# A change to a kernel

A Trainium2 kernel in raw Bass. Each change is traced through the code before it is run; then its result is given, and at the end why.

## The inputs

From the reference program:

~~~python
D_MODEL = 1024
BATCH = 1
SEQ = 256
DEPTH = 2
CHUNK = 64
N_MIXERS = 2
D_FF = 256 * ((8 * D_MODEL // 3 + 255) // 256)
RMS_EPS = 1e-6
L2_EPS = 1e-6
SC_WIDTH = 3
GDN_HEAD_DIM = 128
GDN_K_HEADS = D_MODEL // 128
GDN_V_HEADS = 2 * GDN_K_HEADS
GDN_KEY_DIM = GDN_K_HEADS * GDN_HEAD_DIM
GDN_VAL_DIM = GDN_V_HEADS * GDN_HEAD_DIM
GDN_CONV_WIDTH = 4
GDN_CONV_DIM = 2 * GDN_KEY_DIM + GDN_VAL_DIM
GDN_IN_DIM = GDN_CONV_DIM + GDN_VAL_DIM + 2 * GDN_V_HEADS
N_SC_LAYERS = (DEPTH + 1) // 2
N_GDN_LAYERS = DEPTH // 2
N_NORMS = 6
DEPTH_2 = 1
NSA_HEADS = 8
NSA_KV_HEADS = 2
NSA_HEAD_DIM = 64
NSA_GROUP = NSA_HEADS // NSA_KV_HEADS
NSA_WIDTH = NSA_HEADS * NSA_HEAD_DIM
CMP_BLOCK = 32
CMP_STRIDE = 16
SLC_BLOCK = 64
SLC_TOPK = 16
WINDOW = 512
Q_BLOCK = 128
FORCE_SCORE = 1e4
NEG_INF = -1e30
RWKV_HEADS = 8
RWKV_HEAD_DIM = 64
RWKV_WIDTH = RWKV_HEADS * RWKV_HEAD_DIM
DECAY_RANK = 64
ICLR_RANK = 64
VRES_RANK = 32
GATE_RANK = 128
LNX_EPS = 1e-5 * RWKV_HEAD_DIM
EPS = 1e-6
def setup_inputs(seed=0):
    out = dict(first_inputs(seed))
    for name, value in second_inputs(seed + 1).items():
        if name != "x":
            out[name + "_2"] = value
    return out
def setup_inputs(seed=0):
    import zlib
    import numpy as np
    out = dict(_drawn_inputs(seed))
    spreads = {}
    factors = {'gdn_dt_bias': 53.976,
     'gdn_norm_w': 4.634,
     'qk_gain_2': 8.0,
     'cmp_pe_2': 7.28,
     'rwkv_w_up_2': 4.495,
     'rwkv_k_k_2': 34.162,
     'rwkv_k_a_2': 3.441,
     'rwkv_ln_w_2': 3.864,
     'rwkv_ln_b_2': 23.71,
     'gdn_a_log': 8.0}
    for name, (base, spread) in spreads.items():
        noise = np.random.default_rng([zlib.crc32(name.encode()), seed]).standard_normal(out[name].shape)
        drawn = base * np.exp(spread * noise) if base else spread * noise
        out[name] = __import__('jax').numpy.asarray(drawn.astype(out[name].dtype))
    for name, factor in factors.items():
        out[name] = (out[name] * factor).astype(out[name].dtype)
    return out
~~~

## The kernel

This version passes the check below. Parts that the changes do not touch are left out, as marked.

~~~python
from contextlib import ExitStack
import numpy as np
import concourse.bass as bass
from concourse import mybir
F32 = mybir.dt.float32
F32R = mybir.dt.float32r
ALU = mybir.AluOpType
ACT = mybir.ActivationFunctionType
AX = mybir.AxisListType
P = 128
SEQ = 256
TB = SEQ // P
D = 1024
DC = D // P
D_FF = 2816
FC = D_FF // P
EPS = 1e-6
HEAD = 128
KH, VH = 8, 16
CONV = 4096
ROWS = 2
RAWS, HIGHS = 10, 6
AHEAD = HIGHS - 1
GW = 512
# ... lines 25 to 49 left out
        at = off
# ... lines 51 to 74 left out
    for name, at, n in (("low", 1536, 256), ("k", 512, 512), ("r", 0, 512), ("v", 1024, 512)):
# ... lines 76 to 155 left out
def build(nc, ins, out, stages):
    groups = weight_groups(ins)
    groups = [g for g in groups if g[0].rsplit("_", 1)[0] in stages or g[0] in stages]
    tiles = []
    tiles_of = [[] for _ in groups]
# ... lines 161 to 165 left out
    half_first = {"sc_out": (0, 4, 8), "mix_out": (0, 4, 8), "gdn_out": (0, 8, 12, 16)}
    for gi, g in enumerate(groups):
# ... lines 168 to 179 left out
    first = {}
    for gi, g in enumerate(groups):
        first.setdefault(g[0], gi)
    width = [len(g[2]) * g[3] for g in groups]
    ctx = ExitStack()
    with ctx:
        def sb(name, shape, dt=F32):
            return ctx.enter_context(nc.sbuf_tensor(name, shape, dt))
        def at(name, shape, off, dt=F32):
            return nc.alloc_sbuf_tensor_at(name, shape, dt, offset=off)
        def sem(name):
            return ctx.enter_context(nc.semaphore(name))
        raw_at = (nc.sbuf_base + 31) // 32 * 32
# ... lines 193 to 200 stand in the diff
        hl = at("hl", [P, FC, SEQ], slab_at + FC * SEQ * 4, F32R)
        res = sb("res", [P, TB, D])
        work_at = nc.sbuf_base
        work = sb("work", [P, TB, D])
        gain_at = nc.sbuf_base
        gain = [sb(f"gain{i}", [P, D]) for i in range(2)]
        ident = sb("ident", [P, P])
# ... lines 208 to 216 left out
        gate_s = [[sb(f"gate_s{i}{t}", [P, 256]) for t in range(TB)] for i in range(2)]
        prod = [[sb(f"prod{i}{t}", [P, GW]) for t in range(TB)] for i in range(2)]
        ssq = sb("ssq", [P, TB, 2])
        msq = sb("msq", [P, TB])
        rstd = sb("rstd", [P, TB])
# ... lines 222 to 227 stand in the diff
        for b, part in enumerate(vec_rows):
            r = 0
            for name, _, n in part:
                col[name] = (b, r)
                r += n
        def vcol(name, i):
# ... lines 234 to 249 stand in the diff
        res_in = [[sem(f"res_in{t}{h}") for h in range(2)] for t in range(TB)]
        gain_in = [sem(f"gain_in{i}") for i in range(2)]
# ... lines 252 to 254 left out
        vec_tr = sem("vec_tr")
        vec_ready = sem("vec_ready")
        pre_sq = sem("pre_sq")
        pre_ms = sem("pre_ms")
        pre_rstd = sem("pre_rstd")
# ... lines 260 to 265 left out
        silu_ready = sem("silu_ready")
# ... lines 267 to 269 left out
        conv_half = sem("conv_half")
# ... lines 271 to 276 stand in the diff
        stage_rows = [arena[:, b * P:(b + 1) * P] for b in range(5)]
        class Carve:
            def __init__(self, start, size):
                self.at, self.end = start, start + size
            def __call__(self, name, shape, dt=F32):
                t = at(name, [P] + shape, self.at, dt)
                self.at += 4 * int(np.prod(shape))
                assert self.at <= self.end, name
# ... lines 285 to 311 stand in the diff
        def wait_used(eng, t):
            gi, k0, kn = tiles[t]
            if k0 + kn == groups[gi][4]:
                eng.wait_ge(acc_ready[1], gi + 1)
            else:
                eng.wait_ge(used, early[t + 1])
        def load(sp, t):
            gi, k0, kn = tiles[t]
            n = width[gi]
            _, w, cols, piece, _ = groups[gi]
            if t >= RAWS:
                wait_used(sp, t - RAWS)
# ... lines 324 to 337 left out
        def high_to(act, last):
            while split["high"] <= min(last, len(tiles) - 1):
                t = split["high"]
                gi, _, kn = tiles[t]
                n = kn * width[gi]
                act.wait_ge(landed[t % RAWS], 32 * (t // RAWS + 1))
                if t >= HIGHS:
                    wait_used(act, t - HIGHS)
                nc.scalar.activation(high[t % HIGHS][:, 0:n], raw[t % RAWS][:, 0:n], ACT.Copy).then_inc(high_ready, 1)
                split["high"] += 1
        def low_to(dve, last):
            while split["low"] <= min(last, len(tiles) - 1):
                t = split["low"]
                gi, _, kn = tiles[t]
                n = kn * width[gi]
                dve.wait_ge(high_ready, t + 1)
                nc.vector.tensor_tensor(low[t % RAWS][:, 0:n], raw[t % RAWS][:, 0:n],
                                high[t % HIGHS][:, 0:n].bitcast(F32), ALU.subtract).then_inc(low_ready, 1)
                split["low"] += 1
        def stream_act(act, gi):
            high_to(act, tiles_of[gi][-1] + AHEAD)
        def stream_dve(dve, gi):
            low_to(dve, tiles_of[gi][-1] + AHEAD)
        def tile_products(pe, t, tb, xa, xb, before=None):
            gi, k0, kn = tiles[t]
            n, k = width[gi], groups[gi][4]
            if tb == 0:
# ... lines 365 to 370 stand in the diff
                    before(k0 + kk, tb)
                wh = high[t % HIGHS][:, kk * n:(kk + 1) * n]
                wl = low[t % RAWS][:, kk * n:(kk + 1) * n]
                a, b = (x(k0 + kk, tb) if callable(x) else x[:, k0 + kk, tb * P:(tb + 1) * P] for x in (xa, xb))
# ... lines 375 to 377 left out
            if k0 + kn == k:
                mm.then_inc(acc_ready[tb], 1)
            elif tb == 1:
                mm.then_inc(used, 1)
        def products(pe, gi, xa, xb, before=None, at_=None, then=None, at2=None, then2=None):
            for i, t in enumerate(tiles_of[gi]):
                if then is not None and i == at_:
                    then()
                if then2 is not None and i == at2:
# ... lines 387 to 392 stand in the diff
            for tb in range(TB):
                for i, t in enumerate(ts):
# ... lines 395 to 403 left out
        def last_products(pe, gi, s, xa, xb, before=None, then={}, skip=0):
            body, tail = tail_of(gi)
            for i, t in enumerate(body):
                if i < skip:
                    continue
                if i in then:
                    then[i]()
                for tb in range(TB):
                    tile_products(pe, t, tb, xa, xb, before)
            for t in tail:
                tile_products(pe, t, 0, xa, xb, before)
            for i, t in enumerate(tail):
                if s is not None and i >= len(tail) - 2:
                    turn_x(pe, s, 0, i - len(tail) + 2)
                tile_products(pe, t, 1, xa, xb, before)
        def free_unit(pe, u):
            if u >= 2:
                pe.wait_ge(tr_free[u % 2], u // 2)
        def keep_clock(pe, count, bank=aux[1]):
# ... lines 423 to 434 left out
        def x_high(act, s, tb, hs=range(2)):
# ... lines 436 to 442 left out
        def x_low(dve, s, tb, hs=range(2)):
# ... lines 444 to 451 left out
        def wait_x(pe, s):
            def before(k, tb):
# ... lines 454 to 476 left out
        def branch_square(act, s, c, tb):
            act.wait_ge(acc_ready[tb], s.out + c + 1)
            nc.scalar.activation(prod[c][tb][:, :], at_acc(s.out + c, tb)[:, :], ACT.Square, scale=D ** -0.5 / s.factor,
                                 accum_out=ssq[:, tb, c:c + 1]).then_inc(post_sq[tb], 1)
        def branch_copy(act, s, c, tb):
            act.wait_ge(acc_ready[tb], s.out + c + 1)
            nc.scalar.activation(work[:, tb, c * GW:(c + 1) * GW], at_acc(s.out + c, tb)[:, :],
                                 ACT.Copy).then_inc(left(s.out + c, tb), 1)
        def branch_gain(dve, s, c, tb):
            dve.wait_ge(post_sq[tb], 2 * s.norm + c + 1)
            dve.wait_ge(gain_in[s.norm % 2], 16 * (s.norm // 2 + 1))
            nc.vector.tensor_tensor(work[:, tb, c * GW:(c + 1) * GW], at_acc(s.out + c, tb)[:, :],
                                    gain[s.norm % 2][:, c * GW:(c + 1) * GW], ALU.mult).then_inc(left(s.out + c, tb), 1)
# ... lines 490 to 496 stand in the diff
                branch_gain(dve, s, 1, tb)
                dve.wait_ge(post_rstd, TB * s.norm + tb + 1)
            for c in range(2):
                if s.last:
                    dve.wait_ge(acc_ready[tb], s.out + c + 1)
                    h = res[:, tb, c * GW:(c + 1) * GW]
                    nc.vector.tensor_tensor(h, h, at_acc(s.out + c, tb)[:, :], ALU.add).then_inc(res_ready, 1)
# ... lines 504 to 569 left out
        def silu(act, gi):
            for tb in range(TB):
                act.wait_ge(acc_ready[tb], gi + 1)
                nc.scalar.activation(gate_s[gi % 2][tb][:, :], at_acc(gi, tb)[:, 0:256], ACT.Silu,
                                     scale=prs[:, tb:tb + 1]).then_inc(silu_ready, 1)
        def gate_times_up(dve, gi, sil):
            for tb in range(TB):
                dve.wait_ge(silu_ready, sil + tb + 1)
                nc.vector.scalar_tensor_tensor(prod[gi % 2][tb][:, 0:256], at_acc(gi, tb)[:, 256:512], prs[:, tb:tb + 1],
                                               gate_s[gi % 2][tb][:, :], ALU.mult, ALU.mult).then_inc(left(gi, tb), 1)
        def transpose_prod(pe, gi, u):
            free_unit(pe, u)
            for tb in range(TB):
                wait_left(pe, gi, tb)
            for c in range(2):
                for tb in range(TB):
# ... lines 586 to 591 stand in the diff
            nc.scalar.activation(flat[:, g * 512:(g + 1) * 512], tr[u % 2][:, :], ACT.Copy).then_inc(hh_ready, 1)
        def hidden_low(dve, g, u, hhc):
            dve.wait_ge(hh_ready, hhc + g + 1)
            fh, fl = (x[:, :, :].rearrange("p c t -> p (c t)") for x in (hh, hl))
            s = slice(g * 512, (g + 1) * 512)
            nc.vector.tensor_tensor(fl[:, s], tr[u % 2][:, :], fh[:, s].bitcast(F32), ALU.subtract).then_inc(tr_free[u % 2], 1)
        FG = FC // 2
        class Ffn:
            factor, half_first = 0.5, False
            def __init__(self, name, g0, vector):
                self.name, self.g0, self.gain = name, g0, vector
                self.up, self.out = first[name + "_up"], first[name + "_down"]
                self.head = self.up
# ... lines 605 to 656 stand in the diff
                self.n, self.norm = plan["pre"], plan["post"]
                self.norm_unit = plan["unit"]
                self.unit = plan["unit"] + DC // 2
                plan["pre"] += 1
# ... lines 661 to 665 left out
            def sp(self, sp):
# ... lines 667 to 679 left out
            def pe(self, pe, nxt):
# ... lines 681 to 690 left out
                def before(k, tb):
# ... lines 692 to 695 left out
            def conv_act(self, act, g):
                u = self.unit + g
                act.wait_ge(tr_ready, u + 1)
                for c in range(2):
                    nc.scalar.activation(conv_fm[:, 2 * g + c, :], tr[u % 2][:, c * SEQ:(c + 1) * SEQ], ACT.Copy,
                                         scale=vcol("sc_conv", 2 * DC + 2 * g + c)).then_inc(conv0, 1)
# ... lines 702 to 783 left out
        class Inverse:
# ... lines 785 to 857 left out
            def start_dve(self, dve, r, h):
# ... lines 859 to 870 left out
                for q in range(2):
                    u = self.U(r)[:, p[0] + q:p[-1] + 1:2, 1:64:2]
# ... lines 873 to 879 stand in the diff
            LEAD = 1
            TAIL = ((6, 2), (7, 3), (8, 2), (9, 1))
            FIRST = 2
            VALUES = ({0: ("in", 8), 1: ("taps", 8), 2: ("silu", 8), 3: ("back", 8), 4: ("in", 9), 5: ("taps", 9), 6: ("silu", 9), 7: ("back", 9),
# ... lines 884 to 887 left out
            def __init__(self):
# ... lines 889 to 907 left out
                q0, k0, t0 = arena_at, arena_at + 8192, arena_at + 16384
# ... lines 909 to 942 left out
                self.s_eg = c("gdn_eg", [VH])
                self.s_etail = c("gdn_etail", [VH])
                self.s_nbe = c("gdn_nbe", [VH])
                self.s_qs, self.s_ks, self.s_kr2, self.s_kr = (c("gdn_" + x, [TB, KH]) for x in ("qs", "ks", "kr2", "kr"))
# ... lines 947 to 968 stand in the diff
                self.g_taps = sem("gdn_taps")
# ... lines 970 to 1007 left out
                self.g_oms = sem("gdn_oms")
# ... lines 1009 to 1015 stand in the diff
                self.g_last_t = sem("gdn_last_t")
# ... lines 1017 to 1022 left out
            def sp(self, sp):
                gain_sp(sp, self.norm, ins["norm_g"][1, 3, :])
            def small_sp(self, sp):
                if self.norm:
                    sp.wait_ge(res_ready, 4 * self.norm)
                sp.dma_start(self.s_alog[:, :], ins["gdn_a_log"][0].partition_broadcast(P)).then_inc(self.g_small_in, 16)
                sp.dma_start(self.s_dtb[:, :], ins["gdn_dt_bias"][0].partition_broadcast(P)).then_inc(self.g_small_in, 16)
            def channel_rows_pe(self, pe):
# ... lines 1031 to 1034 left out
                for tb in range(TB):
# ... lines 1036 to 1045 left out
                    mm.then_inc(acc_ready[tb], 1)
# ... lines 1047 to 1055 left out
            def gates_act(self, act):
                gi = self.ba
                for tb in range(TB):
# ... lines 1059 to 1102 stand in the diff
                    gi = self.qk_groups[s // 2]
                    free_unit(pe, u)
# ... lines 1105 to 1110 left out
                    mm.then_inc(tr_ready, 1)
# ... lines 1112 to 1135 left out
            def back_act(self, act, p):
                bank = self.back_bank(p)
# ... lines 1138 to 1144 left out
            def silu_act(self, act, s):
                act.wait_ge(tr_free[(self.unit + s) % 2], (self.unit + s) // 2 + 1)
                x = self.channels(s).rearrange("p c t -> p (c t)")
                nc.scalar.activation(x, x, ACT.Silu).then_inc(self.g_silu, 1)
# ... lines 1149 to 1159 left out
            def norms_dve(self, dve, p):
# ... lines 1161 to 1166 left out
                if p == 3:
                    nc.vector.tensor_scalar(self.s_qe[:, :, :].rearrange("p t (h v) -> p (t h) v", v=2),
                                            self.s_qs[:, :, :].rearrange("p t h -> p (t h)").unsqueeze(2).broadcast_to([P, TB * KH, 2]),
                                            EPS * HEAD, EPS * EPS * HEAD, ALU.mult, ALU.add).then_inc(self.g_qe_ready, 1)
                if p >= 4:
                    nc.vector.tensor_scalar(self.s_ks[:, :, heads], self.s_ks[:, :, heads], EPS, None, ALU.add).then_inc(self.g_ks_ready, 1)
# ... lines 1173 to 1179 stand in the diff
            def key_factors_dve(self, dve):
                dve.wait_ge(self.g_kr_ready, 1)
                nc.vector.tensor_tensor(self.s_br[:, :, :].rearrange("p t (a v) -> p t a v", v=2),
                                        self.s_beta[:, :, :].rearrange("p t (a v) -> p t a v", v=2),
                                        self.s_kr[:, :, :].unsqueeze(3).broadcast_to([P, TB, KH, 2]), ALU.mult).then_inc(self.g_br_ready, 1)
# ... lines 1185 to 1259 left out
            def pe(self, pe, nxt):
                first_products(pe, self)
                self.channel_rows_pe(pe)
                for g in range(1, 4):
# ... lines 1264 to 1270 stand in the diff
                        products(pe, self.qk_groups[g], xh, xl, at_=2, then=lambda: self.pairs_pe(pe, 2 * g - 2))
                    self.pairs_pe(pe, 2 * g - 1)
# ... lines 1273 to 1598 left out
            def spread_pool(self, pool, B):
# ... lines 1600 to 1606 stand in the diff
                    nc.gpsimd.tensor_scalar(self.gm[:, j, :], beyond[:, :], self.s_g[:, tb, h:h + 1], None, ALU.mult).then_inc(self.g_gm_ready, 1)
            def decay_pe(self, pe, B):
                pe.wait_ge(self.g_gm_ready, 8 * B + 8)
                if B == 0:
                    for u in (self.unit + 6, self.unit + 7):
                        pe.wait_ge(tr_free[u % 2], u // 2 + 1)
# ... lines 1613 to 1841 left out
        class Steps:
            def __init__(self, name, order):
                self.sem, self.order, self.n = sem(name), order, 0
                self.at = {x: i + 1 for i, x in enumerate(order)}
            def one(self, name):
                assert self.order[self.n] == name, (self.order[self.n], name)
                self.n += 1
                return 1
# ... lines 1850 to 2013 left out
                            act.wait_ge(self.DV.sem, self.DV.at["kn"])
# ... lines 2015 to 2235 left out
                                                       ALU.mult).then_inc(DV.sem, DV.one(("kn", b, tb) if (b, tb) != (1, 1) else "kn"))
# ... lines 2237 to 2318 left out
                pe.wait_ge(DV.sem, DV.at["kn"])
# ... lines 2320 to 2352 left out
                    pe.wait_ge(DV.sem, DV.at["P", u])
# ... lines 2354 to 2540 left out
                        nc.vector.tensor_scalar(o, o, self.coef[:, u % 2, i:i + 1], None, ALU.mult).then_inc(DV.sem, DV.one(("P", u, b, tb) if i < 3 else ("P", u)))
# ... lines 2542 to 2651 left out
                act.wait_ge(AC.sem, AC.at["kk", 3])
# ... lines 2653 to 3151 left out
            def silu_act(self, act, g):
                u = self.unit + 2 * g
                act.wait_ge(tr_free[u % 2], u // 2 + 1)
                a = self.conv[g % 2][0]
                nc.scalar.activation(a[:, :, :], a[:, :, :], ACT.Silu).then_inc(self.silu_done, 1)
# ... lines 3157 to 3163 left out
            def place(self, x, g):
                x = x[:, :, :].rearrange("p c t -> p (c t)")
                return x[:, g * 512:(g + 1) * 512]
            def high_act(self, act, g):
                act.wait_ge(self.y_done, g + 1)
                nc.scalar.activation(self.place(hh, g), self.y[g % 2][:, :], ACT.Copy).then_inc(self.high_done, 1)
# ... lines 3170 to 3229 left out
        for s_, nxt in follow:
            s_.last = nxt is None
        def rows_start(eng, b, sem_):
            r = 0
            for _, rows, n in vec_rows[b]:
                for c in range(P // rows.shape[1]):
                    eng.dma_start(stage_rows[b][r:r + n, c * rows.shape[1]:(c + 1) * rows.shape[1]], rows).then_inc(sem_, 16)
                r += n
        def x_start(eng, tb):
            for h in range(2):
# ... lines 3240 to 3259 stand in the diff
        for s_ in order:
            if isinstance(s_, (GatedDelta, Mixer)):
                small[tiles_of[s_.head + 3][0]].append(s_.small_sp)
        for s_, nxt in follow:
# ... lines 3264 to 3266 left out
        def _(sp):
# ... lines 3268 to 3284 left out
        def _(pool):
# ... lines 3286 to 3321 left out
        @block.scalar
# ... lines 3323 to 3329 stand in the diff
            x_high(act, order[0], 0, (1,))
            high_to(act, 4)
# ... lines 3332 to 3338 left out
        def _(dve):
            dve.wait_ge(vec_ready, 1)
# ... lines 3341 to 3351 left out
        def _(pe):
            pe.wait_ge(ident_ready, 1)
# ... lines 3354 to 3360 stand in the diff
            for s_, nxt in follow:
# ... lines 3362 to 3368 left out
def kernel(**inputs):
# ... lines 3370 to 3373 left out
    for name in _NAMES:
        a = np.ascontiguousarray(inputs[name])
        arrays[f"in_{name}"] = a
        ins[name] = nc.dram_tensor(f"in_{name}", a.shape, mybir.dt.from_np(a.dtype), kind="ExternalInput").ap()
# ... lines 3378 to 3381 left out
~~~

## The check

Each version is built for the chip and then run in the instruction-level simulator with its race detector on. The run must end, and the outputs must be finite and agree with the reference within bounds. A version can fail by a data race, a semaphore race, a deadlock, NaN or inf, wrong values, a read of memory that it has not written, or a refusal by the build. The simulator fills memory that was never written with NaN and refuses most reads of bytes that still belong to an earlier tile.

## Change 1, to the kernel above

~~~diff
--- before.py
+++ after.py
@@ -193,8 +193,10 @@
         raw = [sb(f"raw{i}", [P, ROWS * GW]) for i in range(RAWS)]
         low = [at(f"low{i}", [P, ROWS * GW], raw_at + i * ROWS * GW * 4, F32R) for i in range(RAWS)]
         high = [sb(f"high{i}", [P, ROWS * GW], F32R) for i in range(HIGHS)]
+        x_at = (nc.sbuf_base + 31) // 32 * 32
         xh = sb("xh", [P, DC, SEQ], F32R)
         xl = sb("xl", [P, DC, SEQ], F32R)
+        xhl = at("xhl", [P, 2, DC, SEQ], x_at, F32R)
         slab_at = nc.sbuf_base
         slab = sb("slab", [P, 2 * FC * SEQ])
         hh = at("hh", [P, FC, SEQ], slab_at, F32R)
@@ -222,6 +224,7 @@
         pss = sb("pss", [P, TB])
         pms = sb("pms", [P, TB])
         prs = sb("prs", [P, TB])
+        peps = sb("peps", [P, TB])
         vec_rows = column_rows(ins)
         vec = sb("vec", [P, 5 * P])
         col = {}
@@ -234,16 +237,16 @@
             b, r = col[name]
             at_ = b * P + r
             return vec[:, at_ + i:at_ + i + 1] if isinstance(i, int) else vec[:, bass.ds(i + at_, 1)]
-        acc = [[ctx.enter_context(nc.psum_tensor(f"acc{i}{t}", [P, GW], F32)) for t in range(TB)] for i in range(2)]
-        banks = acc[0] + acc[1]
-        tr = [ctx.enter_context(nc.psum_tensor(f"tr{i}", [P, GW], F32)) for i in range(2)]
-        aux = [ctx.enter_context(nc.psum_tensor(f"aux{i}", [P, GW], F32)) for i in range(2)]
+        pairs = [ctx.enter_context(nc.psum_tensor(n, [P, 2, GW], F32)) for n in ("acc0", "acc1", "tr", "aux")]
+        acc0, acc1, tr, aux = ([p[:, i, :] for i in range(2)] for p in pairs)
+        acc = [acc0, acc1]
+        banks = acc0 + acc1 + aux
         landed = [sem(f"landed{i}") for i in range(RAWS)]
         high_ready = sem("high_ready")
         low_ready = sem("low_ready")
         used = sem("used")
         acc_ready = [sem(f"acc_ready{t}") for t in range(TB)]
-        acc_free = [sem(f"acc_free{i}") for i in range(2 * TB)]
+        acc_free = [sem(f"acc_free{i}") for i in range(3 * TB)]
         tr_ready = sem("tr_ready")
         tr_free = [sem(f"tr_free{i}") for i in range(2)]
         rows_in = [sem("rows_in_first"), sem("rows_in_rest")]
@@ -271,6 +274,14 @@
         sc_hh = sem("sc_hh")
         sc_hl = sem("sc_hl")
         stored = sem("stored")
+        eps_ready = sem("eps_ready")
+        lo_ready = sem("lo_ready")
+        summed = sem("summed")
+        gate_scaled = sem("gate_scaled")
+        gate_silu = sem("gate_silu")
+        hidden_ready = sem("hidden_ready")
+        hidden_hh = sem("hidden_hh")
+        hidden_hl = sem("hidden_hl")
         arena_at = nc.sbuf_base
         arena = sb("arena", [P, 10 * 1024])
         lvfull = arena[:, 1024:1024 + 384].rearrange("p (l c) -> p l c", l=6)
@@ -285,27 +296,46 @@
                 return t
         conv_fm = arena[:, 0:DC * SEQ].rearrange("p (c t) -> p c t", c=DC)
         y_fm = [arena[:, (DC + 2 * i) * SEQ:(DC + 2 * i + 2) * SEQ] for i in range(2)]
-        place, earlier, count = [], [], [0] * 4
+        c = Carve(arena_at + 8 * 1024, 18 * 1024)
+        lows = [c(f"lows{i}", [4, SEQ]) for i in range(2)]
+        sums = [c(f"sums{i}", [4, SEQ]) for i in range(2)]
+        rb = c("rb", [SEQ])
+        place, earlier, count = [], [], [0] * 6
+        turned_nth, summed_before, turned_count, on_acc = {}, {}, 0, [0] * 4
         for gi, g in enumerate(groups):
-            if g[0] == "gdn_vz":
+            up = g[0] in ("ffn00_up", "ffn01_up", "ffn10_up", "ffn11_up")
+            if up and gi > first[g[0]]:
+                turned_nth[gi] = turned_count
+                turned_count += 1
+                place.append([])
+                if (gi - first[g[0]]) % 2:
+                    on_acc = [turned_count] * 4
+                earlier.append(list(count))
+                continue
+            if up:
+                place.append([4, 5])
+            elif g[0] == "gdn_vz":
                 place.append([0, 1])
             elif first.get("mix_low", len(groups)) <= gi <= first.get("mix_pn0", -1):
                 place.append([0, 1])
             elif g[0] == "gdn_out":
                 place.append([2 * (gi - first["gdn_out"]) + t for t in range(TB)])
             else:
-                low_pair = gi == 0 or 2 in place[-1] or 3 in place[-1]
+                low_pair = not place[-1] or 2 in place[-1] or 3 in place[-1]
                 place.append([0, 1] if low_pair else [2, 3])
             earlier.append([count[b] for b in place[gi]])
             for b in place[gi]:
                 count[b] += 1
+                if b < 4 and on_acc[b]:
+                    summed_before[gi] = on_acc[b]
+                    on_acc[b] = 0
         def at_acc(gi, tb):
             return banks[place[gi][tb]]
         def left(gi, tb):
             return acc_free[place[gi][tb]]
         def wait_left(eng, gi, tb):
             eng.wait_ge(left(gi, tb), earlier[gi][tb] + 1)
-        plan = dict(unit=0, pre=0, post=0, sil=0, hhc=0)
+        plan = dict(unit=0, pre=0, post=0, sil=0, hhc=0, ffn=0)
         early = [0]
         for gi, k0, kn in tiles:
             early.append(early[-1] + (k0 + kn < groups[gi][4]))
@@ -365,6 +395,8 @@
                 pe.wait_ge(low_ready, t + 1)
             if k0 == 0 and earlier[gi][tb]:
                 pe.wait_ge(left(gi, tb), earlier[gi][tb])
+            if k0 == 0 and tb == 0 and gi in summed_before:
+                pe.wait_ge(summed, 2 * summed_before[gi])
             o = at_acc(gi, tb)[:, 0:n]
             for kk in range(kn):
                 if before is not None:
@@ -387,6 +419,23 @@
                     then2()
                 for tb in range(TB):
                     tile_products(pe, t, tb, xa, xb, before)
+        def turned_products(pe, gi, two, then={}):
+            k = groups[gi][4]
+            for i, t in enumerate(tiles_of[gi]):
+                if i in then:
+                    then[i]()
+                _, k0, kn = tiles[t]
+                pe.wait_ge(low_ready, t + 1)
+                for c in range(4):
+                    o = two[c // 2][:, c % 2, :]
+                    for kk in range(kn):
+                        cols = slice(kk * GW + c * P, kk * GW + (c + 1) * P)
+                        nc.tensor.matmul(o, high[t % HIGHS][:, cols], xhl[:, :, k0 + kk, :], start=(k0 + kk == 0), stop=False)
+                        mm = nc.tensor.matmul(o[:, 0:SEQ], low[t % RAWS][:, cols], xh[:, k0 + kk, :], start=False, stop=(k0 + kk == k - 1))
+                    if k0 + kn == k and c % 2:
+                        mm.then_inc(acc_ready[c // 2], 1)
+                    elif c == 3:
+                        mm.then_inc(used, 1)
         def first_products(pe, s):
             before = wait_x(pe, s)
             ts = tiles_of[s.head]
@@ -490,7 +539,10 @@
         def branch_add(dve, s, tb):
             if s.norm is not None:
                 dve.wait_ge(post_sq[tb], 2 * s.norm + 2)
-                nc.vector.tensor_scalar(msq[:, tb:tb + 1], ssq[:, tb, 1:2], ssq[:, tb, 0:1], EPS / s.factor ** 2,
+                if s.unscaled is not None:
+                    dve.wait_ge(eps_ready, s.unscaled + 1)
+                nc.vector.tensor_scalar(msq[:, tb:tb + 1], ssq[:, tb, 1:2], ssq[:, tb, 0:1],
+                                        EPS / s.factor ** 2 if s.unscaled is None else peps[:, tb:tb + 1],
                                         ALU.add, ALU.add).then_inc(post_ms, 1)
                 if s.half_first:
                     branch_gain(dve, s, 0, tb)
@@ -586,6 +638,11 @@
                     mm = nc.tensor.transpose(tr[u % 2][:, c * SEQ + tb * P:c * SEQ + (tb + 1) * P],
                                              prod[gi % 2][tb][:, c * P:(c + 1) * P], ident[:, :])
             mm.then_inc(tr_ready, 1)
+        def gate_times_up_unscaled(dve, gi, sil):
+            for tb in range(TB):
+                dve.wait_ge(silu_ready, sil + tb + 1)
+                nc.vector.tensor_tensor(prod[gi % 2][tb][:, 0:256], at_acc(gi, tb)[:, 256:512], gate_s[gi % 2][tb][:, :],
+                                        ALU.mult).then_inc(left(gi, tb), 1)
         def hidden_high(act, g, u):
             act.wait_ge(tr_ready, u + 1)
             flat = hh[:, :, :].rearrange("p c t -> p (c t)")
@@ -605,52 +662,142 @@
                 self.n, self.norm, self.sil, self.hhc = plan["pre"], plan["post"], plan["sil"], plan["hhc"]
                 self.norm_unit = plan["unit"]
                 self.unit = plan["unit"] + DC // 2
+                self.unscaled = plan["ffn"]
+                plan["ffn"] += 1
                 plan["pre"] += 1
                 plan["post"] += 1
-                plan["unit"] += DC // 2 + FG
-                plan["sil"] += 2 * FG
-                plan["hhc"] += FG
+                plan["unit"] += DC // 2 + (2 if self.n else 4)
+                plan["sil"] += 2
+                plan["hhc"] += 1
+            def two(self, g):
+                return (pairs[0], pairs[1]) if g % 2 else (pairs[2], pairs[3])
+            def groups_done(self, g):
+                return turned_nth[self.up + g] + 1
             def sp(self, sp):
                 gain_sp(sp, self.norm, self.gain)
+            def factors_pe(self, pe):
+                u = self.unit + 1
+                free_unit(pe, u)
+                pe.wait_ge(pre_rstd, TB * (self.n + 1))
+                for tb in range(TB):
+                    mm = nc.tensor.transpose(tr[u % 2][:, tb * P:(tb + 1) * P], prs[:, tb:tb + 1].broadcast_to([P, P]), ident[:, :])
+                mm.then_inc(tr_ready, 1)
+            def first_turned_pe(self, pe, g):
+                gi = self.up + g
+                if g == 1:
+                    for b in range(4):
+                        if earlier[gi][b]:
+                            pe.wait_ge(acc_free[b], earlier[gi][b])
+                elif g == 2:
+                    for b in (4, 5):
+                        pe.wait_ge(acc_free[b], earlier[gi][b])
+                    last = self.unit + (1 if self.n else 3)
+                    for u in (last - 1, last):
+                        pe.wait_ge(tr_free[u % 2], u // 2 + 1)
+                if g > 2:
+                    pe.wait_ge(summed, 2 * self.groups_done(g - 2))
             def pe(self, pe, nxt):
                 first_products(pe, self)
-                if self.n == 0:
-                    rest_of_vec_pe(pe)
                 for g in range(1, FG):
-                    products(pe, self.up + g, xh, xl)
-                    transpose_prod(pe, self.up + g - 1, self.unit + g - 1)
+                    self.first_turned_pe(pe, g)
+                    then = {}
+                    if g == 1:
+                        then = {1: lambda: transpose_prod(pe, self.up, self.unit), 2: lambda: self.factors_pe(pe)}
+                        if self.n == 0:
+                            then[3] = lambda: rest_of_vec_pe(pe, self.unit + 2)
+                    turned_products(pe, self.up + g, self.two(g), then)
                 def before(k, tb):
-                    u = self.unit + k // 2
                     if k % 2 == 0 and tb == 0:
-                        pe.wait_ge(tr_free[u % 2], u // 2 + 1)
-                last = lambda: transpose_prod(pe, self.up + FG - 1, self.unit + FG - 1)
-                last_products(pe, self.out, nxt, hh, hl, before, {2: last})
+                        if k == 0:
+                            pe.wait_ge(tr_free[self.unit % 2], self.unit // 2 + 1)
+                        else:
+                            pe.wait_ge(hidden_hl, self.groups_done(k // 2))
+                last_products(pe, self.out, nxt, hh, hl, before)
+            def factors_act(self, act):
+                u = self.unit + 1
+                act.wait_ge(tr_ready, u + 1)
+                nc.scalar.activation(rb[:, :], tr[u % 2][:, 0:SEQ], ACT.Copy).then_inc(tr_free[u % 2], 1)
+            def low_halves_act(self, act, g):
+                for i, p in enumerate(self.two(g)):
+                    act.wait_ge(acc_ready[i], self.up + g + 1)
+                    nc.scalar.activation(lows[g % 2][:, 2 * i:2 * i + 2, :], p[:, :, SEQ:], ACT.Copy).then_inc(lo_ready, 1)
+            def silu_act(self, act, g):
+                act.wait_ge(gate_scaled, self.groups_done(g))
+                x = sums[g % 2][:, 0:2, :]
+                nc.scalar.activation(x, x, ACT.Silu).then_inc(gate_silu, 1)
+            def place(self, x, g):
+                return x[:, 2 * g:2 * g + 2, :]
+            def high_act(self, act, g):
+                act.wait_ge(hidden_ready, self.groups_done(g))
+                nc.scalar.activation(self.place(hh, g), sums[g % 2][:, 2:4, :], ACT.Copy).then_inc(hidden_hh, 1)
             def act(self, act, nxt):
                 rms_known(act, self)
                 for g in range(FG):
-                    stream_act(act, self.up + g)
-                    silu(act, self.up + g)
-                    if g:
-                        hidden_high(act, g - 1, self.unit + g - 1)
-                    if self.n == 0 and g == 0:
-                        rest_of_vec_act(act)
-                high_to(act, tiles_of[self.out][1] + AHEAD)
-                hidden_high(act, FG - 1, self.unit + FG - 1)
+                    gi = self.up + g
+                    ahead = tiles_of[gi][-1] + AHEAD
+                    stream_act(act, gi)
+                    if g == 0:
+                        silu(act, gi)
+                        continue
+                    if g == 1:
+                        hidden_high(act, 0, self.unit)
+                        self.factors_act(act)
+                        if self.n == 0:
+                            rest_of_vec_act(act, self.unit + 2)
+                    self.low_halves_act(act, g)
+                    high_to(act, ahead + 1)
+                    self.silu_act(act, g)
+                    high_to(act, ahead + 2)
+                    self.high_act(act, g)
                 between_act(act, self, nxt)
+            def unscaled_dve(self, dve):
+                dve.wait_ge(pre_ms, TB * (self.n + 1))
+                nc.vector.tensor_scalar(peps[:, :], pms[:, :], EPS / self.factor ** 2, None, ALU.mult).then_inc(eps_ready, 1)
+            def sums_dve(self, dve, g):
+                n = self.groups_done(g)
+                for i, p in enumerate(self.two(g)):
+                    dve.wait_ge(lo_ready, 2 * n - 1 + i)
+                    if i == 0 and g > 2:
+                        dve.wait_ge(hidden_hl, n - 2)
+                    nc.vector.tensor_tensor(sums[g % 2][:, 2 * i:2 * i + 2, :], p[:, :, 0:SEQ], lows[g % 2][:, 2 * i:2 * i + 2, :],
+                                            ALU.add).then_inc(summed, 1)
+            def low_dve(self, dve, g):
+                dve.wait_ge(hidden_hh, self.groups_done(g))
+                nc.vector.tensor_tensor(self.place(hl, g), sums[g % 2][:, 2:4, :], self.place(hh, g).bitcast(F32),
+                                        ALU.subtract).then_inc(hidden_hl, 1)
             def dve(self, dve, nxt):
                 rms_known(dve, self)
+                self.unscaled_dve(dve)
                 for g in range(FG):
-                    stream_dve(dve, self.up + g)
-                    gate_times_up(dve, self.up + g, self.sil + 2 * g)
-                    if g:
-                        hidden_low(dve, g - 1, self.unit + g - 1, self.hhc)
-                low_to(dve, tiles_of[self.out][1] + AHEAD)
-                hidden_low(dve, FG - 1, self.unit + FG - 1, self.hhc)
+                    gi = self.up + g
+                    ahead = tiles_of[gi][-1] + AHEAD
+                    stream_dve(dve, gi)
+                    if g == 0:
+                        gate_times_up_unscaled(dve, gi, self.sil)
+                        continue
+                    if g == 1:
+                        hidden_low(dve, 0, self.unit, self.hhc)
+                    self.sums_dve(dve, g)
+                    low_to(dve, ahead + 2)
+                    self.low_dve(dve, g)
                 between_dve(dve, self, nxt)
+            def gate_pool(self, pool, g):
+                n = self.groups_done(g)
+                x = sums[g % 2]
+                if g == 1:
+                    u = self.unit + 1
+                    pool.wait_ge(tr_free[u % 2], u // 2 + 1)
+                pool.wait_ge(summed, 2 * n - 1)
+                nc.gpsimd.tensor_tensor(x[:, 0:2, :], x[:, 0:2, :], rb[:, :].unsqueeze(1).broadcast_to([P, 2, SEQ]), ALU.mult).then_inc(gate_scaled, 1)
+                pool.wait_ge(gate_silu, n)
+                pool.wait_ge(summed, 2 * n)
+                nc.gpsimd.tensor_tensor(x[:, 2:4, :], x[:, 2:4, :], x[:, 0:2, :], ALU.mult).then_inc(hidden_ready, 1)
             def pool(self, pool, nxt):
+                for g in range(1, FG):
+                    self.gate_pool(pool, g)
                 between_pool(pool, self, nxt)
         class ShortConv:
-            factor, half_first = 1.0, True
+            factor, half_first, unscaled = 1.0, True, None
             def __init__(self):
                 self.cv, self.b, self.out = first["sc_cv"], first["sc_b"], first["sc_out"]
                 self.head = self.cv
@@ -873,7 +1020,7 @@
                     nc.vector.tensor_tensor(u, u, self.X[:, q, p[0] // 2:p[0] // 2 + n, :], ALU.subtract).then_inc(self.u_ready, 1)
         class GatedDelta:
             NB = KH // 2
-            factor, half_first = 1.0, True
+            factor, half_first, unscaled = 1.0, True, None
             FILL = (13 * (1,),) + 2 * ((2, 1, 1, 1, 1, 1, 1, 1, 1, 1, 1, 2, 1),) + (
                 (1, 1, 1, 1, 1, 1, 1, 1, 1, 1, 1, 2, 1),)
             LAST = (2, 2, 1, 1, 1, 1, 2, 2, 0)
@@ -947,22 +1094,11 @@
                 self.s_br, self.s_br2, self.s_qe = (c("gdn_" + x, [TB, VH]) for x in ("br", "br2", "qe"))
                 self.oss, self.orn = c("gdn_oss", [TB, VH]), c("gdn_orn", [TB, VH])
                 self.nrs = c("gdn_nrs", [4])
-                self.g_nrs = sem("gdn_nrs")
                 self.g_small_in = sem("gdn_small_in")
-                self.g_e1 = sem("gdn_e1")
-                self.g_ax = sem("gdn_ax")
-                self.g_axn = sem("gdn_axn")
-                self.g_absx = sem("gdn_absx")
-                self.g_e2 = sem("gdn_e2")
-                self.g_ln = sem("gdn_ln")
-                self.g_beta1 = sem("gdn_beta1")
-                self.g_beta_ready = sem("gdn_beta_ready")
-                self.g_ea = sem("gdn_ea")
-                self.g_g_ready = sem("gdn_g_ready")
-                self.g_sp = sem("gdn_sp")
+                self.GA = Steps("gdn_gates_act", [("e1", 0), ("e1", 1), "ea", "e2", "ln"])
+                self.GD = Steps("gdn_gates_dve", ["nrs", ("x", 0), ("x", 1), "axn", "absx", "beta1", "beta", "sp", "g"])
                 self.g_G_psum = sem("gdn_G_psum")
                 self.g_ba_psum = sem("gdn_ba_psum")
-                self.g_x_ready = sem("gdn_x_ready")
                 self.g_eg_ready = sem("gdn_eg_ready")
                 self.g_nbe_ready = sem("gdn_nbe_ready")
                 self.g_tap3 = sem("gdn_tap3")
@@ -1009,7 +1145,6 @@
                 self.g_orn_ready = sem("gdn_orn_ready")
                 self.g_o_normed = sem("gdn_o_normed")
                 self.g_o_gated = sem("gdn_o_gated")
-                self.g_zsilu = sem("gdn_zsilu")
                 self.g_zhh = sem("gdn_zhh")
                 self.inv = Inverse("gdn_inv", (range(8),), 6, lambda r: self.A[r % 2], lambda r: self.Uc[r % 2], self.T, self.X,
                                    ((aux[0],),), ((aux[1], banks[3]),))
@@ -1059,44 +1194,44 @@
                     act.wait_ge(acc_ready[tb], gi + 1)
                     nc.scalar.activation(self.sq[0][0:2 * VH, tb * P:(tb + 1) * P], at_acc(gi, tb)[0:2 * VH, 0:P],
                                          ACT.Copy).then_inc(left(gi, tb), 1)
-                act.wait_ge(self.g_nrs, 1)
+                act.wait_ge(self.GD.sem, self.GD.at["nrs"])
                 act.wait_ge(self.g_ba_psum, 1)
                 for tb in range(TB):
                     nc.scalar.activation(self.s_e[:, tb, 0:VH], aux[1][:, 64 + 2 * VH * tb:64 + 2 * VH * tb + VH], ACT.Exp,
-                                         scale=self.nrs[:, tb:tb + 1]).then_inc(self.g_e1, 1)
+                                         scale=self.nrs[:, tb:tb + 1]).then_inc(self.GA.sem, self.GA.one(("e1", tb)))
                 act.wait_ge(self.g_small_in, 32)
-                nc.scalar.activation(self.s_alog[:, :], self.s_alog[:, :], ACT.Exp).then_inc(self.g_ea, 1)
-                act.wait_ge(self.g_absx, 1)
-                nc.scalar.activation(self.s_e[:, :, VH:2 * VH], self.s_e[:, :, 2 * VH:3 * VH], ACT.Exp, scale=-1.0).then_inc(self.g_e2, 1)
-                act.wait_ge(self.g_e2, 1)
-                nc.scalar.activation(self.s_e[:, :, VH:2 * VH], self.s_e[:, :, VH:2 * VH], ACT.Ln, bias=1.0).then_inc(self.g_ln, 1)
+                nc.scalar.activation(self.s_alog[:, :], self.s_alog[:, :], ACT.Exp).then_inc(self.GA.sem, self.GA.one("ea"))
+                act.wait_ge(self.GD.sem, self.GD.at["absx"])
+                nc.scalar.activation(self.s_e[:, :, VH:2 * VH], self.s_e[:, :, 2 * VH:3 * VH], ACT.Exp, scale=-1.0).then_inc(self.GA.sem, self.GA.one("e2"))
+                act.wait_ge(self.GA.sem, self.GA.at["e2"])
+                nc.scalar.activation(self.s_e[:, :, VH:2 * VH], self.s_e[:, :, VH:2 * VH], ACT.Ln, bias=1.0).then_inc(self.GA.sem, self.GA.one("ln"))
             def decay_sums_act(self, act):
                 act.wait_ge(self.g_G_psum, 1)
                 nc.scalar.activation(self.s_eg[:, :], aux[1][:, 0:VH], ACT.Exp).then_inc(self.g_eg_ready, 1)
                 nc.scalar.activation(self.s_etail[:, :], aux[1][:, VH:2 * VH], ACT.Exp).then_inc(self.g_eg_ready, 1)
             def gates_dve(self, dve):
-                nc.vector.tensor_scalar(self.nrs[:, 0:TB], prs[:, :], -1.0, None, ALU.mult).then_inc(self.g_nrs, 1)
+                nc.vector.tensor_scalar(self.nrs[:, 0:TB], prs[:, :], -1.0, None, ALU.mult).then_inc(self.GD.sem, self.GD.one("nrs"))
                 dve.wait_ge(self.g_small_in, 32)
-                dve.wait_ge(self.g_e1, TB)
+                dve.wait_ge(self.GA.sem, self.GA.at["e1", 1])
                 for tb in range(TB):
                     nc.vector.scalar_tensor_tensor(self.s_x[:, tb, :], aux[1][:, 64 + 2 * VH * tb + VH:64 + 2 * VH * (tb + 1)],
-                                                   prs[:, tb:tb + 1], self.s_dtb[:, :], ALU.mult, ALU.add).then_inc(self.g_x_ready, 1)
-                dve.wait_ge(self.g_x_ready, TB)
-                nc.vector.tensor_scalar(self.s_e[:, :, 2 * VH:3 * VH], self.s_x[:, :, :], -1.0, None, ALU.mult).then_inc(self.g_axn, 1)
-                dve.wait_ge(self.g_axn, 1)
+                                                   prs[:, tb:tb + 1], self.s_dtb[:, :], ALU.mult, ALU.add).then_inc(self.GD.sem, self.GD.one(("x", tb)))
+                dve.wait_ge(self.GD.sem, self.GD.at["x", 1])
+                nc.vector.tensor_scalar(self.s_e[:, :, 2 * VH:3 * VH], self.s_x[:, :, :], -1.0, None, ALU.mult).then_inc(self.GD.sem, self.GD.one("axn"))
+                dve.wait_ge(self.GD.sem, self.GD.at["axn"])
                 nc.vector.tensor_tensor(self.s_e[:, :, 2 * VH:3 * VH], self.s_e[:, :, 2 * VH:3 * VH], self.s_x[:, :, :],
-                                        ALU.max).then_inc(self.g_absx, 1)
-                nc.vector.tensor_scalar(self.s_beta[:, :, :], self.s_e[:, :, 0:VH], 1.0, None, ALU.add).then_inc(self.g_beta1, 1)
-                dve.wait_ge(self.g_beta1, 1)
-                nc.vector.reciprocal(self.s_beta[:, :, :], self.s_beta[:, :, :]).then_inc(self.g_beta_ready, 1)
-                dve.wait_ge(self.g_ln, 1)
+                                        ALU.max).then_inc(self.GD.sem, self.GD.one("absx"))
+                nc.vector.tensor_scalar(self.s_beta[:, :, :], self.s_e[:, :, 0:VH], 1.0, None, ALU.add).then_inc(self.GD.sem, self.GD.one("beta1"))
+                dve.wait_ge(self.GD.sem, self.GD.at["beta1"])
+                nc.vector.reciprocal(self.s_beta[:, :, :], self.s_beta[:, :, :]).then_inc(self.GD.sem, self.GD.one("beta"))
+                dve.wait_ge(self.GA.sem, self.GA.at["ln"])
                 nc.vector.scalar_tensor_tensor(self.s_x[:, :, :], self.s_x[:, :, :], 0.0, self.s_e[:, :, VH:2 * VH],
-                                               ALU.max, ALU.add).then_inc(self.g_sp, 1)
-                dve.wait_ge(self.g_sp, 1)
-                dve.wait_ge(self.g_ea, 1)
+                                               ALU.max, ALU.add).then_inc(self.GD.sem, self.GD.one("sp"))
+                dve.wait_ge(self.GD.sem, self.GD.at["sp"])
+                dve.wait_ge(self.GA.sem, self.GA.at["ea"])
                 nc.vector.scalar_tensor_tensor(self.s_g[:, :, :], self.s_x[:, :, :], -1.0,
                                                self.s_alog[:, :].unsqueeze(1).broadcast_to([P, TB, VH]),
-                                               ALU.mult, ALU.mult).then_inc(self.g_g_ready, 1)
+                                               ALU.mult, ALU.mult).then_inc(self.GD.sem, self.GD.one("g"))
             def pairs_pe(self, pe, s):
                 if s < 8:
                     u = self.unit + s
@@ -1173,7 +1308,7 @@
                     dve.wait_ge(self.g_ks_ready, B + 1)
                     nc.vector.reciprocal(self.s_kr2[:, :, heads], self.s_ks[:, :, heads]).then_inc(self.g_kr2_ready, 1)
                     dve.wait_ge(self.g_kr2_ready, B + 1)
-                    dve.wait_ge(self.g_beta_ready, 1)
+                    dve.wait_ge(self.GD.sem, self.GD.at["beta"])
                     nc.vector.tensor_tensor(self.s_br2[:, :, vheads].rearrange("p t (a v) -> p t a v", a=2),
                                             self.s_beta[:, :, vheads].rearrange("p t (a v) -> p t a v", a=2),
                                             self.s_kr2[:, :, heads].unsqueeze(3).broadcast_to([P, TB, 2, 2]), ALU.mult).then_inc(self.g_br2_ready, 1)
@@ -1264,7 +1399,7 @@
                     if g == 1:
                         products(pe, self.qk_groups[g], xh, xl, at_=1, then=lambda: self.turn_gates_pe(pe), at2=2,
                                  then2=lambda: self.pairs_pe(pe, 0))
-                        pe.wait_ge(self.g_g_ready, 1)
+                        pe.wait_ge(self.GD.sem, self.GD.at["g"])
                         nc.tensor.matmul(aux[1][:, 0:VH], upto[:, :], self.s_g[:, 1, :], start=True, stop=True)
                         nc.tensor.matmul(aux[1][:, VH:2 * VH], beyond[:, :], self.s_g[:, 0, :], start=True, stop=True).then_inc(self.g_G_psum, 1)
                     else:
@@ -1600,7 +1735,7 @@
                 if B:
                     pool.wait_ge(self.g_D_psum, 2 * B - 1)
                 else:
-                    pool.wait_ge(self.g_g_ready, 1)
+                    pool.wait_ge(self.GD.sem, self.GD.at["g"])
                 for j in range(8):
                     a, v, tb = j // 4, j // 2 % 2, j % 2
                     h = 4 * B + 2 * a + v
@@ -3240,20 +3375,25 @@
                 eng.dma_start(res[:, tb, h * GW:(h + 1) * GW], ins["x"][0, tb * P:(tb + 1) * P, h * GW:(h + 1) * GW]).then_inc(res_in[tb][h], 16)
         def rows_count(parts):
             return 16 * sum(P // x[1].shape[1] for b in parts for x in vec_rows[b])
-        def vec_turn(pe, b):
+        def vec_turn(pe, bank, at_, b):
             n = sum(x[2] for x in vec_rows[b])
-            nc.tensor.transpose(aux[b // 4][:, b % 4 * P:b % 4 * P + n], stage_rows[b][0:n, :], ident[0:n, 0:n]).then_inc(vec_tr, 1)
-        def vec_copy(act, b):
+            return nc.tensor.transpose(bank[:, at_:at_ + n], stage_rows[b][0:n, :], ident[0:n, 0:n])
+        def vec_copy(act, bank, at_, b):
             n = sum(x[2] for x in vec_rows[b])
-            nc.scalar.activation(vec[:, b * P:b * P + n], aux[b // 4][:, b % 4 * P:b % 4 * P + n], ACT.Copy).then_inc(vec_ready, 1)
-        def rest_of_vec_pe(pe):
+            return nc.scalar.activation(vec[:, b * P:b * P + n], bank[:, at_:at_ + n], ACT.Copy)
+        def rest_of_vec_pe(pe, unit):
             pe.wait_ge(rows_in[1], rows_count(range(1, 5)))
-            for b in range(1, 5):
-                vec_turn(pe, b)
-        def rest_of_vec_act(act):
-            act.wait_ge(vec_tr, 5)
-            for b in range(1, 5):
-                vec_copy(act, b)
+            for u in (unit, unit + 1):
+                free_unit(pe, u)
+                b = 1 + 2 * (u - unit)
+                vec_turn(pe, tr[u % 2], 0, b)
+                vec_turn(pe, tr[u % 2], P, b + 1).then_inc(tr_ready, 1)
+        def rest_of_vec_act(act, unit):
+            for u in (unit, unit + 1):
+                act.wait_ge(tr_ready, u + 1)
+                b = 1 + 2 * (u - unit)
+                vec_copy(act, tr[u % 2], 0, b).then_inc(vec_ready, 1)
+                vec_copy(act, tr[u % 2], P, b + 1).then_inc(tr_free[u % 2], 1)
         small = {}
         for s_ in order:
             small.setdefault(tiles_of[s_.head + 3 if s_.head + 3 < len(groups) else s_.head][0], []).append(s_.sp)
@@ -3323,7 +3463,7 @@
         def _(act):
             x_start(act, 0)
             act.wait_ge(vec_tr, 1)
-            vec_copy(act, 0)
+            vec_copy(act, aux[0], 0, 0).then_inc(vec_ready, 1)
             act.wait_ge(vec_ready, 1)
             x_high(act, order[0], 0, (0,))
             high_to(act, 0)
@@ -3354,7 +3494,7 @@
             pe.wait_ge(consts, 2)
             keep_clock(pe, 8)
             pe.wait_ge(rows_in[0], rows_count([0]))
-            vec_turn(pe, 0)
+            vec_turn(pe, aux[0], 0, 0).then_inc(vec_tr, 1)
             for h in range(2):
                 turn_x(pe, order[0], 0, h)
             keep_clock(pe, 8)
~~~

### Trace

1. Hunks in order.
 - `xhl` aliases `xh` and `xl` from `x_at`. `peps` is new.
 - PSUM becomes four two-bank pairs; `banks` gains `aux` as 4 and 5; `acc_free` grows to six.
 - Eight semaphores are added, and `lows`, `sums`, `rb` are carved from the arena.
 - `place`, `earlier`, `count`, `summed_before` are rebuilt; later up groups get `[]`.
 - `tile_products` gains a `summed` wait. `turned_products` is new.
 - `branch_add` takes `peps`. Ffn is rewritten on all engines.
 - Gdn gate semaphores become `GA` and `GD`.
 - The rest of `vec` is turned through `tr` units.

2. Layout. `xh` is 8*256*4 = 8192 bytes, a multiple of 32, so `xl` follows it and `xhl[:, :, k, :]` is xh then xl, 512 columns. Four pairs of 4 KiB fill the 16 KiB of PSUM exactly. `lows` 8192 + `sums` 8192 + `rb` 1024 = 17408, under 18432. They occupy arena bytes 8192 to 25600. `stage_rows` ends at 2560 and `lvfull` at 5632, so neither is hit. `y_fm` lies on `lows[0]`, but ShortConv and Ffn are separated by the x of each stage. The gdn regions overlap too.

3. Do the turned products accumulate correctly? For each c the bank `two[c // 2][:, c % 2, :]` is its own. The k=0 high matmul starts all 512 columns; low times xh adds to columns 0:256 with `start=False`. The PSUM page of the Trainium skill says the flag clears the whole bank, and no other group shares it. Left half holds wh·xh+wl·xh, right half wh·xl; `sums_dve` adds them. The right half never gets a `stop=True` of its own, and that skill page gives the last flag no effect on hardware; it says nothing of the simulator. Output is 512 fp32, one bank. The moving view is three-dimensional against a flat output of equal count; no printed line rejects it.

4. Values. Columns c=0,1 are gate and 2,3 up, matching `at_acc(...)[:, 0:256]` and `256:512` of group 0. `factors_pe` transposes a broadcast `prs`, so `rb[m, t]` = prs[t] on every partition. Gate is scaled by it, up is not, in group 0 likewise. The output is then y/r, and the norm needs EPS·(1/r²)/factor². `peps = pms * EPS / factor**2` gives this if `pms` already includes the epsilon; the lines that write `pms` are left out. `branch_add` waits `eps_ready` at `unscaled + 1`.

5. Bank placing. Group 0 of ffn00 gets [4,5]; then ten `[]`; out gets [0,1] since `not place[-1]`; out+1 gets [2,3]. Is aux[0] still being read by `vec_copy` when group 0 writes it? ACT waits `vec_ready` 1 before `x_high`, and PE waits for x; ordered. `on_acc` after g=9 equals that group's done number; out and out+1 each wait `summed >= 2*n9`. Both DVE and ACT reads of acc0/acc1 precede that, as `lo_ready` gates the sums.

6. Tr and aux for g=2. `acc_free[4]` and `[5]` must reach `earlier[gi][b]`, 1 in ffn00, raised by `gate_times_up_unscaled`, itself after `silu`. The last units are unit+2, unit+3 at n=0, otherwise unit, unit+1; both `tr_free` counts are waited. Units reserved are 4+4 or 4+2, agreeing with use. g=3 waits `summed` of g=1, g=4 that of g=2, up to g=10. Who protects tr from `turn_x` after g=10? `before` at k=20 waits `hidden_hl` of g=10, and the turn follows all tail tb=0 tiles.

7. Deadlock trial, ffn00, tiles 0-4 group 0, 5-8 g=1.
 - ACT in g=0 goes to tile 9, needing used of tile 3. In g=1 it goes to 13, needing tile 7. PE does tile 7 before `then[3]`, which waits unit free, so ACT reaches `hidden_high` and DVE `hidden_low`.
 - `rest_of_vec_act` then gets its `tr_ready`.
 - `high_to(ahead + 1)` = 14 needs tile 8, done. After silu, 15 needs tile 9; PE's g=2 waits only earlier work and low 9 exists, since DVE had reached 13.
 - Middle, g=5: the extra tile needs g=6's first, which needs `summed` of g=4; done.
 - Last, g=10: `ahead + 2` needs out tile 0, which needs g=9's sums and `tr_free` of unit; done. The stream ends at out tile 6, where the old code ended. No cycle.

8. Tile slots. Last turned tile: c=3 increments `acc_ready[1]`; others increment `used` at c=3. This agrees with `early` and `wait_used`.

9. SBUF chains. `lows[1]` is rewritten at g=3 only after `acc_ready`, which follows PE's wait for g=1's `summed`. `sums` is rewritten after `hidden_hl` n-2, which follows pool, silu and high reads. `rb` is waited by pool through `tr_free` of unit+1. Pool touches only SBUF. Counts: `lo_ready` waits 2n-1, 2n; `summed` waits 2n-1, 2n; matching two per group.

10. Semaphore races. Does `tr_free` with DVE and ACT increments mix? unit+2 is written only after unit was freed, so increments are ordered. `GA` has e1,e1,ea,e2,ln, the ACT order; `GD` has nrs,x,x,axn,absx,beta1,beta,sp,g, the DVE order. Each has one engine. PE and pool wait for 9 at "g".

11. `vec_ready` now totals 3, not 5. Printed waits ask only 1. A larger wait in left-out lines would hang, but none is shown. The first copy of each unit signals `vec_ready` and the second frees the bank; ACT is strict FIFO in the Trainium skill's queue text.

12. Parity of later groups may change: sc's head is now on [0,1]. Waits follow `place`, so generic groups adapt. Hard-named uses such as `banks[3]` in `Inverse` sit partly in lines left out and give no finding.

13. Weighing. No printed line yields a fault. The riskiest new access is g=2's overwrite of tr and aux, closed by the `tr_free` and `acc_free` waits in `first_turned_pe`. Residual risk lies in flipped banks, other `keep_clock` calls on aux[1], and how the builder takes the three-dimensional moving operand. The forecast is a pass.

Verdict before the run: it passes the check (chance of passing: 75 in 100).

### Result

The version read memory that it had not written, or went out of bounds.

~~~text
RuntimeError: Attempt to read data for sbuf tensor xhl_59 (id: 34) accessed memory that's potentially conflicting with
  - xh (line 187, 
~~~

## Trying a fix

The message names the reader, `xhl_59`, and the tensor that its bytes conflict with, `xh`; line 187 is the kernel's allocating line inside `sb`, and the rest is cut off. The change keeps `xh` and `xl` allocated with `sb` and lays a third tensor, `xhl`, over them at `x_at`. No printed line writes through `xhl`: its only use is the moving operand `xhl[:, :, k0 + kk, :]` in `turned_products`. The 8*256*4 = 8192 bytes of its first half therefore still belong to `xh`, and those of its second half to `xl`. `low` over `raw` differs, being written as `low` before it is read. The three names must share one tensor. Allocating `xhl` and taking views does this for every writer and reader at once. The PSUM `pairs` are already views, and `lows`, `sums` and `rb` are written through their own names.

~~~diff
--- before.py
+++ after.py
@@ -194,8 +194,6 @@
         low = [at(f"low{i}", [P, ROWS * GW], raw_at + i * ROWS * GW * 4, F32R) for i in range(RAWS)]
         high = [sb(f"high{i}", [P, ROWS * GW], F32R) for i in range(HIGHS)]
-        x_at = (nc.sbuf_base + 31) // 32 * 32
-        xh = sb("xh", [P, DC, SEQ], F32R)
-        xl = sb("xl", [P, DC, SEQ], F32R)
-        xhl = at("xhl", [P, 2, DC, SEQ], x_at, F32R)
+        xhl = sb("xhl", [P, 2, DC, SEQ], F32R)
+        xh, xl = (xhl[:, i, :, :] for i in range(2))
         slab_at = nc.sbuf_base
         slab = sb("slab", [P, 2 * FC * SEQ])
~~~

One tensor now owns all 16384 bytes per partition, so a write through `xh` or `xl` serves a read through `xhl`. Size and layout stay the same, and each half remains contiguous for a rearrangement. The new risk is a left-out line that needs a tensor handle where a view now stands; printed uses only index. The first failure could also hide a later fault, such as a left-out wait on `vec_ready`. A pass is likelier than not. Chance of passing: 80 in 100.

The patched version passed the check.

The run confirms that views of one tensor satisfy the check; the patched version was not run on a chip. The engines read and write the same bytes in the same order, so the patch only quiets the check, legitimately, by giving the bytes one owner. It gives up no overlap and no part of the change. "Printed uses only index" is false: `xh` and `xl` are also passed whole and tested with `callable(x)`.

## Why change 1 failed

The rule is the check's own: it refuses most reads of bytes that still belong to an earlier tile, and an equal address does not transfer them. Before the change the up products took `xh` and `xl` under their own names, and that version passed; the lines that write them are left out.

For a chip, the printed code points to the same bytes: `x_at` is rounded up to 32 and the size of `xh` is a multiple of 32, so `xl` follows it and `xhl` names the bytes of both. The turned products follow `first_products`, which takes its waits for x from `wait_x`, whose lines are left out. The only objection shown is the checker's.

The trace in hindsight. Step 2 stopped too soon at "`xh` is 8*256*4 = 8192 bytes, a multiple of 32, so `xl` follows it and `xhl[:, :, k, :]` is xh then xl". That sentence holds for the addresses, but the step took equal addresses to be enough. It never asked who writes those bytes under the name `xhl`, though the check's own text says that most reads of bytes of an earlier tile are refused.

Step 13's "No printed line yields a fault" was false: the overlaid allocation and the read through it are both in the diff. It ranked the overwrite of tr and aux as the riskiest new access, though the new name with no printed writer stood in the first hunk. Step 2's "ShortConv and Ffn are separated by the x of each stage" was asserted, not traced. Step 1's "Ffn is rewritten on all engines" is too wide: its `sp` method stands unchanged in the diff. Step 3's worry about the three-dimensional moving operand is answered by the pass: the patched version keeps it.

To carry over. When a change lays a new tensor by offset over existing allocations, check that something writes it under its own name before the first read; the right address alone does not satisfy this simulator, while a view sliced from one allocation does.
